# A change to a kernel

A Trainium2 kernel in raw Bass. Each change is traced through the code before it is run; then its result is given, and at the end why.

## The inputs

From the reference program:

~~~python
D_MODEL = 1024
BATCH = 1
SEQ = 256
DEPTH = 1
CHUNK = 64
N_MEM = 256
EPS = 1e-6
SB_HEADS = 8
SB_HEAD_DIM = 64
SB_WIDTH = SB_HEADS * SB_HEAD_DIM
SB_Q_BLOCK = 128
GDN_HEADS = 4
GDN_HEAD_DIM = 128
GDN_WIDTH = GDN_HEADS * GDN_HEAD_DIM
CONV_WIDTH = 4
X_HEADS = 4
X_HEAD_DIM = D_MODEL // X_HEADS
PEER_HEADS = 8
PEER_KEYS = 128
PEER_EXPERTS = PEER_KEYS * PEER_KEYS
PEER_TOPK = 16
PEER_QDIM = 256
PEER_TOKEN_BLOCK = 128
IN_SPLIT_SIZES = (SB_WIDTH, SB_WIDTH, SB_WIDTH, GDN_WIDTH, GDN_WIDTH, GDN_WIDTH, GDN_WIDTH,
                  GDN_HEADS, GDN_HEADS, D_MODEL, D_MODEL)
IN_COLS = 3 * SB_WIDTH + 4 * GDN_WIDTH + 2 * GDN_HEADS + 2 * D_MODEL
GLA_HEADS = 4
GLA_DK = 128
GLA_DV = 128
GLA_LOWRANK = 16
GLA_TAU = 16.0
GLA_QK = GLA_HEADS * GLA_DK
GLA_V = GLA_HEADS * GLA_DV
SGU_GROUPS = 4
SGU_GROUP_DIM = 128
SGU_BLOCK = 128
SGU_W = SGU_GROUPS * SGU_GROUP_DIM
PEER_DKEY = 256
PEER_NKEYS = 128
PEER_EXPERTS_2 = PEER_NKEYS * PEER_NKEYS
def setup_inputs(seed=0):
    out = dict(first_inputs(seed))
    for name, value in second_inputs(seed + 1).items():
        if name != "x":
            out[name + "_2"] = value
    return out
def setup_inputs(seed=0):
    import zlib
    import numpy as np
    out = dict(_drawn_inputs(seed))
    spreads = {}
    factors = {'g_cross': 3.327,
     'g_mem': 2.79,
     'gla_norm_g_2': 67.424,
     'sgu_ln_g_2': 154.462,
     'sgu_ln_b_2': 156.218,
     'sgu_b_2': 74.261,
     'g_peer': 3.065,
     'norm2_g_2': 21.175}
    for name, (base, spread) in spreads.items():
        noise = np.random.default_rng([zlib.crc32(name.encode()), seed]).standard_normal(out[name].shape)
        drawn = base * np.exp(spread * noise) if base else spread * noise
        out[name] = __import__('jax').numpy.asarray(drawn.astype(out[name].dtype))
    for name, factor in factors.items():
        out[name] = (out[name] * factor).astype(out[name].dtype)
    return out
~~~

## The kernel

This version passes the check below. Parts that the changes do not touch are left out, as marked.

~~~python
import numpy as np
import concourse.bass as bass
from concourse import mybir
from contextlib import ExitStack
F32 = mybir.dt.float32
F32R = mybir.dt.float32r
U32 = mybir.dt.uint32
ALU = mybir.AluOpType
ACT = mybir.ActivationFunctionType
AX = mybir.AxisListType
D = 1024
WR = 4
UR = 8
FD = 640
RAW_COLS = 512
# ... lines 16 to 21 stand in the diff
NEG = -1e30
(C_ID, C_L, C_UI, C_US, C_NLI, C_N1, C_NEG, C_M1, C_M1T, C_LC, C_SG, C_IOTA, C_END) = (
# ... lines 24 to 56 left out
        self.handle, self.by, self.count, self.values = handle, by, 0, {}
    def up(self, *step):
        self.count += self.by
        self.values[step] = self.count
        return self.handle, self.by
    def at(self, *step):
        return self.handle, self.values.get(step, 1) if Signal.counting else self.values[step]
    def now(self):
        return self.handle, self.count
class Ring:
# ... lines 67 to 78 left out
    def index(self, use):
        return (self.turn.get(use, 0) if Signal.counting else self.turn[use]) % len(self.places)
# ... lines 81 to 96 left out
    def wait_ge(self, *a):
        return self
    def then_inc(self, *a):
        return self
    def matmul(self, *a, **k):
        return self
# ... lines 103 to 114 left out
T_GATHER = {1: (351, 1.75), 2: (1268, 2.0)}
# ... lines 116 to 122 stand in the diff
LATER = 91
def dense_beat(l, c):
    return T_DENSE[l][0] + T_DENSE[l][1] * c
def dense_act(l, n):
    return dense_beat(l, 4 * n + 3) + 1
def gate_out(l, t, j):
    return T_GATE[l, t][0] + T_GATE[l, t][1] * (j + 1) + 1.4
# ... lines 130 to 146 left out
    return FIRST_SCORE[j] if (l, t) == (1, 0) else sel_beat(l, t, j) + (-4 if j else 5)
# ... lines 148 to 153 stand in the diff
        sb = lambda name, shape, dt=F32: ctx.enter_context(nc.sbuf_tensor(name, shape, dt))
# ... lines 155 to 159 left out
        VH, VL = sb("v_hi", [128, 2, D - RAW_COLS], F32R), sb("v_lo", [128, 2, D - RAW_COLS], F32R)
        SPARE = sb("spare_sb", [128, 4 * RAW_COLS])
        AB0 = sb("ab_sb", [128, 1024])
        BIG = sb("big_sb", [128, 32768])
        WSH, WSL = sb("wsm_hi", [128, 128], F32R), sb("wsm_lo", [128, 128], F32R)
        CST = sb("cst_sb", [128, C_END * 128])
        VEC = sb("vec_sb", [128, V_END])
        X = sb("x_sb", [128, 2, D])
        NT = sb("nt_sb", [128, 4096])
# ... lines 169 to 173 left out
        ROW = sb("row_sb", [128, D])
        SUB = sb("sub_sb", [128, 2, 256])
        SM = sb("sm_sb", [128, 420])
        with ExitStack() as early:
            GL = early.enter_context(nc.sbuf_tensor("g_lo", [128, 2, 256], F32R))
# ... lines 179 to 182 left out
        H = sb("h_sb", [128, 128])
        with ExitStack() as early:
            GH = early.enter_context(nc.sbuf_tensor("g_hi", [128, 2, 256], F32R))
        EF = sb("ef_sb", [128, 2, 2, 128])
        NP = ctx.enter_context(nc.psum_tensor("bank_n", [128, 1024], F32))
        banks = [NP[:, 0:512], NP[:, 512:1024]] + [ctx.enter_context(nc.psum_tensor(f"bank{i}", [128, 512], F32)) for i in range(2, 8)]
# ... lines 189 to 239 left out
        GM = BIG[:, :].rearrange("p (b c t) -> p b c t", b=2, c=128)
        UB = [BIG[:, i * D:(i + 1) * D] for i in range(UR)]
# ... lines 242 to 248 left out
        TN = [tb3, ta3]
# ... lines 250 to 257 stand in the diff
        LSL = [NT[:, 0:FD], CST[:, C_US * 128:C_US * 128 + FD], CST[:, C_US * 128 + FD:C_US * 128 + 2 * FD]] + [
            SPARE[:, i * FD:(i + 1) * FD] for i in range(3)]
        sums = [[banks[0], banks[1]], [banks[4], banks[5]]]
        total = [sums[0][0][:, 0:D - FD], [sums[1][0][:, :], sums[1][1][:, :]]]
# ... lines 262 to 276 left out
        x_in, mem_in, w_in, kq_in, mq_in, tq_in, sub_in, u_in, ut_in, v_in, low_in, out_in = slots = [
            [landing(f"{n}{i}") for i in range(k)] for n, k in (
                ("x_in", 2), ("mem_in", 2), ("w_in", WR), ("kq_in", 4), ("mq_in", 4), ("tq_in", 4), ("sub_in", 6), ("u_in", UR), ("ut_in", DR), ("v_in", 6), ("low_in", 6), ("out", 2))]
        ring_a, ring_b, ring_c, ring_m = Ring(banks[2:4]), Ring(banks[4:6]), Ring(banks[6:8]), Ring(banks[0:2])
# ... lines 281 to 307 left out
        pooled = lambda k: k % POOLDOT == 1
        def sync_program(e):
# ... lines 310 to 334 left out
            def weights():
# ... lines 336 to 338 left out
                def up(t, half_, beats):
                    for n in range(2):
                        yield beats[n]
                        chunk(("up", 1, t, half_, n), UP[1, half_] + n, (mix_p, "up", 1, t, half_, n))
# ... lines 343 to 387 left out
                    yield from query(1, h, b)
# ... lines 389 to 395 stand in the diff
                    chunk(("in2", n), 58 + n, (split_v, "lo", ("in2", n)))
                def up(t, h, n):
                    chunk(("up", 2, t, h, n), UP[2, h] + n, (mix_p, "up", 2, t, h, n))
# ... lines 399 to 414 left out
                e.wait_ge(*proj_p.at("mm", ("in2", 15)))
# ... lines 416 to 432 left out
            def rows():
                yield 119.5
# ... lines 435 to 444 stand in the diff
                e.dma_start(WLR, a["wlr"]).then_inc(*wlr_in.up("all"))
                e.dma_start(SGB, a["sgub"]).then_inc(*sgub_in.up("all"))
                yield 1077
                e.wait_ge(*sel_p.at("s", 1, 1, 3))
                e.dma_start(SUB[:, 0, :], a["subk2"]).then_inc(*subk2_in.up("all"))
                yield 1136
# ... lines 451 to 457 stand in the diff
                    n = subkey_place(t, h)
# ... lines 459 to 465 left out
                e.wait_ge(*proj_p.at("mm", ("mv", 3)))
                for h in range(2, 6):
                    load(0, h)
                for t, h, b in ((0, 6, FIRST_SEL[0] + 12), (1, 4, T_SEL[1, 1][0] + 10)):
                    yield b
                    e.wait_ge(*sel_p.at("s", 1, t, 0))
                    load(t, h)
                    load(t, h + 1)
            def dense(l):
                for c in range(128):
                    yield dense_beat(l, c - DR) + 0.2 if c >= DR else (352, 1250)[l - 1]
                    if c == 0:
                        e.wait_ge(*proj_p.at("mm", ("mv", 3) if l == 1 else ("in2", 15)))
                    if c >= DR:
                        e.wait_ge(*dense_p.at("c", l, c - DR))
# ... lines 481 to 490 stand in the diff
                        if s - 6 < 128 - TAIL:
                            e.wait_ge(*val_v.at("vl", l, s - 6))
                        e.wait_ge(*val_p.at("whole", l, s - 6))
                    lo_ = FD if ts == (0,) else 0
# ... lines 495 to 501 stand in the diff
                                    X[:, t, h * 512:(h + 1) * 512]).then_inc(*out_in[t].up(h))
            in_turn(first(), weights(), weights2(), rows(), subkeys(), dense(1), values(1), dense(2), values(2), store())
            for t in range(2):
                e.wait_ge(*out_in[t].at(1))
        def tensor_program(e):
# ... lines 507 to 587 left out
            def gdn(t):
# ... lines 589 to 720 left out
            def row(what, l, ring, place, beat):
                yield beat
                for h in range(2):
                    bk = take(ring, ("row", what, l, h), (row_a, what, l, h))
                    if h == 0:
                        e.wait_ge(*row_in.at(what, l))
                    e.matmul(bk[:, :], cm(C_UI)[0:1, :], place[0:1, h * 512:(h + 1) * 512], start=True, stop=True).then_inc(*row_p.up(what, l, h))
# ... lines 728 to 805 left out
            def mixer1(t):
                if t == 0:
                    yield from up(1, 0, 0, OSB[0], (169.4, 172.8), [stick_a.at("out", 0, 1)])
                    yield from up(1, 0, 1, OG[0], (176.2, 179.6), [gdn_v.at(0, "og")])
                    yield from square(("sq", 1), 0, 213, mix_v.at("mg", 1, 0, 1))
                else:
                    yield from up(1, 1, 0, OSB[1], (288, 291.4), [stick_a.at("out", 1, 1)])
                    yield from up(1, 1, 1, OG[1], (295, 298.4), [gdn_v.at(1, "og")])
                    yield from square(("sq", 1), 1, 302, mix_v.at("mg", 1, 1, 1))
                yield from cross(t)
# ... lines 816 to 820 left out
            def peer_norm(l, t):
                b = {(1, 0): 294, (1, 1): 292 + LATER, (2, 0): 1234, (2, 1): 1280}[l, t]
                yield from transposed(ring_a, ("peer", l), t, N[:, t, :], (b, b + 0.8), "n3", norm_a)
            def queries(l, t):
# ... lines 825 to 838 left out
            def scores(l, t):
# ... lines 840 to 852 left out
            def experts(l, t):
                yield T_GATE[l, 1][0] - 5 if t else T_GATE[l, t][0] - 6
                bk = take(ring_c, ("et", l, t), (gate_v, "eq", l, 1, 31) if t else (gate_a, "et", l, 0))
                e.wait_ge(*sel_v.at("er", l, t, 3))
                for w in range(2):
                    i = e.transpose(hs(bk, w), EF[:, t, w, :], ident)
                i.then_inc(*gate_p.up("et", l, t))
            def dense(l):
                for c in range(128):
                    yield dense_beat(l, c)
                    if c % 4 == 0:
                        bk = take(ring_b, ("h", l, c // 4), (dense_a, "h", l, c // 4))
                        if c == 0:
                            e.wait_ge(*norm_a.at("tab", "peer", l, 1, 1))
                    e.wait_ge(*ut_in[c % DR].at(l, c))
                    for k in range(8):
                        i = e.matmul(hs(bk, c % 4), UT[:, c % DR, k * 128:(k + 1) * 128], TN[1][:, k, :], start=k == 0, stop=k == 7)
                    i.then_inc(*dense_p.up("c", l, c))
            def gates(l, t):
# ... lines 872 to 877 left out
                else:
                    e.wait_ge(*dot_v.at("mu", l, 7))
                e.transpose(bk[:, 0:128], GATE[:, 1, :] if t else H[:, :], ident).then_inc(*gate_p.up("at", l, t))
                for j in range(32):
                    yield T + dt * j + 2
                    place = ab[j % len(ab)]
                    bk = take(ring_a, ("gm", l, t, j), (gate_v if t and groups_before(l, j) else gate_a, "gm", l, t, j))
                    e.wait_ge(*gate_a.at("sc", l, t, j))
                    for n in range(4):
# ... lines 887 to 895 stand in the diff
                        for x in range(2):
                            take(ring_b, ("sums", l, x), (fin_v, "fin", l, 1, 1))
                    yield T_VAL[l][0] + T_VAL[l][1] * s - 0.5
                    e.wait_ge(*v_in[vslot(s)].at(l, s))
                    if s == 0:
                        e.wait_ge(*gate_a.at("gm", l, 1, 31))
# ... lines 902 to 913 stand in the diff
                        if part == 0:
                            e.wait_ge(*val_a.at("gh", l, s))
                        else:
                            e.wait_ge(*val_v.at(("", "gl", "vl")[part], l, s))
                        for w, t in enumerate(ts):
                            i = e.matmul(total[1][1] if t else total[0], x[:, w, :], y[:, b, (0 if t else FD - RAW_COLS):],
                                         start=part == 0 and s == 0, stop=False)
                        if part:
                            i.then_inc(*val_p.up(f"p{part}", l, s))
# ... lines 923 to 1001 left out
            def sgu(t):
                yield (1129, 1196)[t]
                bk = take(ring_c, ("sgu", t), (sgu_v, t, "yb"))
# ... lines 1005 to 1008 left out
                for g in range(4):
                    e.matmul(hs(bk, g), hs(XC, g), hs(SWT, g), start=True, stop=False)
# ... lines 1011 to 1018 stand in the diff
                    row("final", 2, ring_c, ROW, T_VAL[2][0] + 20))
        def scalar_program(e):
# ... lines 1021 to 1024 left out
            def squares(step, src, beats, ready):
                for h in range(2):
                    yield beats[h]
                    for r in ready[h]:
                        e.wait_ge(*r)
                    if h == 0 and norm_a.count:
                        e.wait_ge(*norm_a.now())
                    act(half(JUNK, h), half(src, h), ACT.Square, accum_out=small(1, "sq", *step, h)).then_inc(*norm_a.up("sq", *step, h))
# ... lines 1033 to 1044 left out
            def norm_mem():
                for t in range(2):
                    yield from squares(("mem", t), MN[:, t, :], (22 + t, 22.3 + t), [[mem_in[t].at("mem")], []])
            def split_one(use, beat):
                yield beat
                (wh, wl), free = (ring_s2 if second(use) else ring_s).take(use, (proj_p, "mm", use))
                for f in free:
                    e.wait_ge(*f)
# ... lines 1053 to 1061 stand in the diff
                e.wait_ge(*wsm_in.at("all"))
                copy(WSH[:, 0:64], WSM).then_inc(*split_a.up("wsm", 1))
# ... lines 1064 to 1147 left out
            def gdn(t):
# ... lines 1149 to 1250 left out
            def row(what, l, place, beat):
                yield beat
                for h in range(2):
                    e.wait_ge(*row_p.at(what, l, h))
                    copy(half(place, h), ring_c.place(("row", what, l, h))[:, :]).then_inc(*row_a.up(what, l, h))
            def mixer1(t):
# ... lines 1257 to 1286 left out
            def peer_norm(l, t):
# ... lines 1288 to 1300 left out
            def queries(l, t):
                for j in range(4):
                    yield turned_beat(l, t, j)
                    e.wait_ge(*sel_p.at("q", l, t, 2 * j + 1))
                    if j or t:
                        e.wait_ge(*sel_p.at("s", l, *((t, j - 1) if j else (0, 3))))
                    elif l == 2:
                        e.wait_ge(*sgu_p.at(1))
                    copy(SW[:, 0:512], ring_c.place(("q", l, t, j))[:, :]).then_inc(*sel_a.up("qt", l, t, j))
            def softmax(l, t):
                for j in range(4):
                    yield sel_beat(l, t, j) + 23
                    F = SV[:, j % 2, :]
                    e.wait_ge(*sel_v.at("nb", l, t, j))
                    for h in range(2):
                        act(GATE[:, t, j * 32 + h * 16:j * 32 + (h + 1) * 16], F[:, 192 + 16 * h:208 + 16 * h], ACT.Exp,
                            bias=F[:, 224 + h:225 + h], accum_out=F[:, 226 + h:227 + h]).then_inc(*sel_a.up("ge", l, t, j, h))
            def experts(l):
# ... lines 1319 to 1330 left out
            def dense(l):
# ... lines 1332 to 1349 left out
            def gates(l, t):
# ... lines 1351 to 1358 left out
                copy(GATE[:, t, :], ring_c.place(("at", l, t))[:, 0:128]).then_inc(*gate_a.up("at", l, t))
                e.wait_ge(*gate_a.now())
                def place_out(j):
                    done = groups_before(l, j) if t else 0
                    part = lying(l, done)[1]
                    if j == 0:
                        e.wait_ge(*sel_p.at("q", l, 1, 7))
                    if done < 32:
                        e.wait_ge(*gate_p.at("mm", l, t, j))
                        copy(GM[:, t, part, 4 * j:4 * j + 4], by_chunk(ring_a.place(("gm", l, t, j))[:, :])[:, part, :]).then_inc(*gate_a.up("gm", l, t, j))
                for j in range(32):
                    yield T + dt * j + 1
                    place = ab[j % len(ab)]
                    e.wait_ge(*gate_v.at("eq", l, t, j))
                    for n in range(4):
                        i = copy(hs(place, n), hs(place, n), GATE[:, t, 4 * j + n:4 * j + n + 1])
                    i.then_inc(*gate_a.up("sc", l, t, j))
                    if j:
                        yield gate_out(l, t, j - 1)
                        place_out(j - 1)
# ... lines 1379 to 1385 stand in the diff
                    if s > 1:
                        e.wait_ge(*val_p.at("p1", l, s - 2))
                        e.wait_ge(*val_v.at("vl", l, s - 2))
                    elif s == 0:
                        e.wait_ge(*dense_p.at("c", l, 127))
                    copy(VH[:, b, :], VSL[vslot(s)][:, RAW_COLS:D]).then_inc(*val_a.up("vh", l, s))
# ... lines 1392 to 1406 stand in the diff
                    yield from squares(("n2", t), X[:, t, :], (b, b + 0.6), [[norm_v.at("fin", 1, t, h)] for h in range(2)])
                    yield from hi(norm_a, ("n2",), T2[t], t, (1049.5 + 34 * t, 1050 + 34 * t), [norm_v.at("tab", "n2", t, h) for h in range(2)])
            def keys():
                for t in range(2):
                    for n in range(4):
                        yield ((1055, 1058.5, 1076.5, 1080), (1087.5, 1091, 1094.3, 1097.7))[t][n]
                        dst = (K2 if n < 2 else V2)[t][:, n % 2 * 256:n % 2 * 256 + 256]
                        bk = (ring_a if n < 2 else ring_b).place(("kv", n))
                        e.wait_ge(*kv_p.at("kv", n, t))
                        copy(dst, bk[:, t * 256:(t + 1) * 256]).then_inc(*kv_a.up(n, t))
# ... lines 1417 to 1437 left out
            def gla(t):
# ... lines 1439 to 1462 left out
                if t == 0:
                    yield at(1121)
                    e.wait_ge(*gla_p.at(t, "kv", 0))
                    copy(ST2, ring_c.place(("gla", t, "kv", 0))[:, :]).then_inc(*gla_a.up(t, "st", 0))
# ... lines 1467 to 1474 left out
            def sgu(t):
                yield (1122.5, 1189.5)[t]
                e.wait_ge(*sgu_v.at(t, "xc"))
# ... lines 1478 to 1484 stand in the diff
                    final(2, 0), final(2, 1))
        def vector_program(e):
            def tt(out, x, y, op):
                return e.tensor_tensor(out, x, y, op)
            def ts(out, x, s1, op0, s2=None, op1=None):
                return e.tensor_scalar(out, x, s1, s2, op0, op1) if op1 is not None else e.tensor_scalar(out, x, s1, None, op0)
            def stt(out, x, s, y, op0, op1):
                return e.scalar_tensor_tensor(out, x, s, y, op0, op1)
            def mean(step, beats):
# ... lines 1494 to 1496 left out
                ts(s0, s0, D * EPS, ALU.add).then_inc(*norm_v.up("s0", *step))
# ... lines 1498 to 1500 left out
                ts(m, s1, s0, ALU.add, 1.0 / D, ALU.mult).then_inc(*norm_v.up("ms", *step))
# ... lines 1502 to 1594 left out
            def gdn(t):
# ... lines 1596 to 1733 left out
            def mixer1(t):
# ... lines 1735 to 1742 left out
                for n in range(2):
# ... lines 1744 to 1754 left out
                    for h in (2 * n, 2 * n + 1):
                        ts(PP[t][:, h, :], PP[t][:, h, :], rc[:, h:h + 1], ALU.mult).then_inc(*cross_v.up("pn", t, h))
# ... lines 1757 to 1762 left out
            def weighted(what, l, t, dst, beats):
                for h in range(2):
                    yield beats[h]
                    if h == 0:
                        e.wait_ge(*norm_g.at(what, l, t))
                        e.wait_ge(*row_a.at("peer" if what == "peer" else "final", l, 1))
                    stt(half(dst, h), half(X[:, t, :], h), small(1, "r", what, l, t), half(ROW, h), ALU.mult, ALU.mult).then_inc(
                        *norm_v.up("n3" if what == "peer" else "fin", *(("peer",) if what == "peer" else ()), l, t, h))
            def peer_norm(l, t):
                b = {(1, 0): 288.6, (1, 1): 288.6 + LATER, (2, 0): 1232, (2, 1): 1278}[l, t]
# ... lines 1773 to 1779 stand in the diff
                S2 = SW[:, 512:1024]
# ... lines 1781 to 1783 left out
                for j in range(4):
# ... lines 1785 to 1794 left out
                    for v in range(4):
                        yield beat(v)
                        if v == 0:
                            e.wait_ge(*sel_p.at("s", l, t, j))
# ... lines 1799 to 1875 left out
            def experts(l):
                T, dt = T_DOT[l]
                for k in range(128):
                    g = UB[k % UR]
                    yield T + dt * k
                    if not pooled(k):
                        if k == 0:
                            e.wait_ge(*norm_a.at("np", l, 1))
                        e.wait_ge(*u_in[k % UR].at(l, k))
                        e.tensor_tensor_reduce(g, g, NP[:, :], 1.0, 0.0, ALU.mult, ALU.add, H[:, k:k + 1]).then_inc(*dot_v.up("dot", l, k))
            def weights(l):
                T, dt = T_DOT[l]
                for k in range(15, 128, 16):
                    yield T + dt * min(k + 9, 131)
                    hb = H[:, k - 15:k + 1]
                    e.wait_ge(*dot_a.at("act", l, k // 16))
                    e.wait_ge(*sel_v.at("gf", l, 0, k // 32))
                    tt(hb, hb, GATE[:, 0, k - 15:k + 1], ALU.mult).then_inc(*dot_v.up("mu", l, k // 16))
            def gates(l, t):
# ... lines 1895 to 1906 left out
                for j in range(32):
# ... lines 1908 to 1913 left out
                    elif j == 0:
                        e.wait_ge(*(gate_p.at("mm", l, 1, 31) if t == 0 else proj_p.at("mm", ("mv", 3) if l == 1 else ("in2", 15))))
                    tt(place.rearrange("p (w j c) -> p w j c", w=2, j=4), io.unsqueeze(1).unsqueeze(1).broadcast_to([128, 2, 4, 128]),
                       which[:, :, 4 * j:4 * j + 4].unsqueeze(3).broadcast_to([128, 2, 4, 128]), ALU.is_equal).then_inc(*gate_v.up("eq", l, t, j))
# ... lines 1918 to 1924 left out
            def dense(l):
                for n in range(32):
                    done, p = gates_before(l, n), dense_place(l, n)
                    yield dense_act(l, n) + (6 if l == 1 else 2.5)
                    if done:
                        e.wait_ge(*gate_a.at("gm", l, 1, done - 1))
                        e.wait_ge(*dense_a.at("h", l, n))
                        x = GM[:, 1, 4 * p:4 * p + 4, 0:4 * done]
                        tt(x, x, HB[n % 4][:, :, 0:4 * done], ALU.mult).then_inc(*dense_v.up("w", l, n))
# ... lines 1934 to 1946 stand in the diff
                    gh, gl = [x[:, b, 0:n * 128].rearrange("p (a t) -> p a t", a=n) for x in (GH, GL)]
                    e.wait_ge(*val_a.at("gh", l, s))
                    tt(gl, gs, f32(gh), ALU.subtract).then_inc(*val_v.up("gl", l, s))
# ... lines 1950 to 1960 stand in the diff
                yield 965
                e.wait_ge(*val_v.now())
# ... lines 1963 to 1965 left out
                tt(r4(SWT), r4(SWT), cm4(C_SG), ALU.mult).then_inc(*sgu_v.up("mask"))
# ... lines 1967 to 1972 stand in the diff
            def gla(t):
# ... lines 1974 to 1979 left out
                stt(s1, s1, 0.0, s0, ALU.min, ALU.subtract).then_inc(*gla_v.up(t, "la"))
# ... lines 1981 to 2018 left out
            def sgu(t):
# ... lines 2020 to 2029 left out
                ts(sm, sm, -1.0 / 512, ALU.mult).then_inc(*sgu_v.up(t, "mean"))
                e.wait_ge(*sgu_v.now())
                ts(XC, SV2[t], sm, ALU.add).then_inc(*sgu_v.up(t, "xc"))
                yield b + 5
                e.wait_ge(*sgu_a.at(t))
                ts(m, ss, 1.0 / 512, ALU.mult, EPS, ALU.add).then_inc(*sgu_v.up(t, "m"))
# ... lines 2036 to 2039 left out
                stt(XC, XC, r, LNR[:, 0:512], ALU.mult, ALU.mult).then_inc(*sgu_v.up(t, "xr"))
                e.wait_ge(*sgu_v.now())
                tt(XC, XC, LNR[:, 512:1024], ALU.add).then_inc(*sgu_v.up(t, "vn"))
# ... lines 2043 to 2046 left out
                else:
# ... lines 2048 to 2054 stand in the diff
        def gpsimd_program(e):
            def root(out, x, n):
                return e.tensor_tensor(out, x, vec(V_MHALF) if n == 1 else vec(V_MHALF).broadcast_to([128, n]), ALU.pow)
            def rstd(step, beat):
                yield beat
                e.wait_ge(*norm_v.at("ms", *step))
                root(small(1, "r", *step), small(1, "ms", *step), 1).then_inc(*norm_g.up(*step))
            def norms():
                yield 5.5
                e.wait_ge(*vec_in.at("all"))
                yield from rstd(("x", 0), 6)
                yield from rstd(("x", 1), 7)
                yield from rstd(("mem", 0), 24)
                yield from rstd(("mem", 1), 31)
                yield from rstd(("cross", 0), 229)
# ... lines 2070 to 2083 stand in the diff
                root(small(8, "r8", t), small(8, "ss", t), 8).then_inc(*gdn_g.up(t, "r8"))
                yield gdn_beat(t, 152.4)
                e.wait_ge(*gdn_v.at(t, "f2"))
                root(small(4, "fac", t), small(4, "fac", t), 4).then_inc(*gdn_g.up(t, "fac"))
            def gather(out, table, k):
                return e.indirect_dma_start(out, None, table, bass.IndirectOffsetOnAxis(ap=IDX[:, k:k + 1], axis=0))
            def rows(l):
                T, dt = T_GATHER[l]
                for k in range(128):
# ... lines 2093 to 2095 left out
                    if k == 0:
                        e.wait_ge(*proj_p.at("mm", ("mv", 3) if l == 1 else ("in2", 15)))
                    if l == 2 and k in (0, 2):
                        e.wait_ge(*mix_p.at("sq", 2, 1, k // 2))
                    if k >= UR:
                        e.wait_ge(*(dot_a if pooled(k - UR) else dot_v).at("dot", l, k - UR))
                    gather(UB[k % UR], a[f"u{l}"], k).then_inc(*u_in[k % UR].up(l, k))
            def dots(l):
                T, dt = T_GATHER[l]
                for k in range(1, 128, POOLDOT):
                    yield T + dt * (k + 6) + 0.9
                    if k == 1:
# ... lines 2108 to 2114 stand in the diff
                        e.wait_ge(*dot_v.at("mu", l, 7))
                    if n >= LOWS + 6:
                        e.wait_ge(*low_v.at(l, n - 6))
                    elif n == LOWS + 3:
                        e.wait_ge(*dense_p.at("c", l, 127))
                    elif 3 <= n < LOWS + 3:
                        e.wait_ge(*low_v.at(l, n - 3))
                    gather(LSL[low_slot(n)], a[f"vl{l}"], n).then_inc(*low_in[low_slot(n)].up(l, n))
# ... lines 2123 to 2157 left out
def lay_out(i):
# ... lines 2159 to 2176 left out
    chunked = lambda u: u.reshape(128, 128, 8, 128).transpose(1, 3, 2, 0).reshape(128, 128, 1024)
# ... lines 2178 to 2197 left out
    out = {
# ... lines 2199 to 2201 left out
        "subk1": f("peer_subkeys")[0].transpose(0, 3, 1, 2).reshape(8, 128, 256),
# ... lines 2203 to 2209 stand in the diff
def kernel(**inputs):
# ... lines 2211 to 2215 left out
    aps["out"] = nc.dram_tensor("out_0_dram", (256, D), F32, kind="ExternalOutput").ap()
# ... lines 2217 to 2219 left out
~~~

## The check

Each version is built for the chip and then run in the instruction-level simulator with its race detector on. The run must end, and the outputs must be finite and agree with the reference within bounds. A version can fail by a data race, a semaphore race, a deadlock, NaN or inf, wrong values, a read of memory that it has not written, or a refusal by the build. The simulator fills memory that was never written with NaN and refuses most reads of bytes that still belong to an earlier tile. The race detector takes semaphore waits and drains, with what follows from them, as order. Queue order serves between TensorE's matmuls and transposes, except in the row-tile case below; on another engine it does not order a compute instruction's write after an earlier compute instruction's read, whatever the distance. It also counts as data races, when nothing orders them, two engines on one PSUM bank and 32-partition quadrant, reads included; two matmuls from different row tiles of one tiling mode into one bank and quadrant; and two Pool instructions in which different Q7 cores both read or both write the same 16 partitions, the cores being counted from each operand's start partition. A wait on an engine's compute instruction covers its earlier compute instructions. Most reads of SBUF or PSUM bytes last written under another tensor's name are refused, padding included.

## Change 1, to the kernel above

~~~diff
--- before.py
+++ after.py
@@ -16,6 +16,7 @@
 DR = 4
 TAIL = 8
 POOLDOT = 3
+FULL = (1,)
 P_NORM2, P_STICK1, P_GDN1 = -1, 6, 4
 P_TILE1 = ((0, 0), (1, 0))
 EPS = 1e-6
@@ -116,7 +117,9 @@
 T_DOT = {1: (359, 1.75), 2: (1282, 2.0)}
 T_DENSE = {1: (396, 2.05), 2: (1290, 2.4)}
 T_GATE = {(1, 0): (598, 1.7), (1, 1): (510, 1.7), (2, 0): (1545, 1.7), (2, 1): (1470.3, 1.7)}
-T_VAL = {1: (768, 2.1), 2: (1713, 2.4)}
+T_VAL = {1: (768, 2.1, 2.85), 2: (1713, 2.4, 3.2)}
+T_ROW = {1: (590, 4.6), 2: (1536, 4.6)}
+EARLY = 38
 T_LOW = {1: (600, 2.3), 2: (1547, 2.3)}
 LOWS = 24
 LOW_PACE = 1.15
@@ -148,6 +151,8 @@
 def low_slot(n):
     return n % 3 if n < LOWS else (n - LOWS) % 6
 def low_beat(l, n):
+    if l in FULL:
+        return T_ROW[l][0] + T_ROW[l][1] * n if n < EARLY else T_VAL[l][0] + T_VAL[l][2] * (n - EARLY)
     return T_LOW[l][0] + T_LOW[l][1] * n if n < LOWS else T_VAL[l][0] + T_VAL[l][1] * LOW_PACE * (n - LOWS)
 def build(nc, a):
     with ExitStack() as ctx:
@@ -250,8 +255,11 @@
         XS2, T2 = [B2(5120, 1024), B2(2048, 1024)], [k8(B2(3072, 1024)), k8(B2(4096, 1024))]
         GLU = {1: ACT.Gelu, 2: ACT.Gelu_apprx_tanh}
         CORD = list(range(64, 128)) + list(range(64))
-        STEPS = [(c, (0, 1)) for c in CORD[:-TAIL]] + [(c, (t,)) for t in range(2) for c in CORD[-TAIL:]]
-        LAST = (127, 127 + TAIL)
+        BOTH = [(c, (0, 1)) for c in CORD[:-TAIL]] + [(c, (t,)) for t in range(2) for c in CORD[-TAIL:]]
+        steps = lambda l: [(c, (1,)) for c in CORD] if l in FULL else BOTH
+        last = lambda l, t: 127 + TAIL * (t == 1 and l not in FULL)
+        gated = lambda l: (1,) if l in FULL else (0, 1)
+        step_of = lambda l, c: CORD.index(c)
         VSL = [SW[:, 0:D], SW[:, D:2 * D]] + [NT[:, o:o + D] for o in (3072, 1024, 2048)] + [AB0[:, :]]
         vslot = lambda s: s % 6
         HB = [NT[:, o:o + 512].rearrange("p (c t) -> p c t", c=4) for o in (1024, 1536, 3072, 3584)]
@@ -389,7 +397,10 @@
             def weights2():
                 for n in range(4):
                     yield 860 + 32 * n
-                    e.wait_ge(*val_v.at("gl", 1, STEPS.index((79 + 16 * n, (0, 1)))))
+                    if 1 in FULL:
+                        e.wait_ge(*sel_p.at("q", 1, 1, 7))
+                    else:
+                        e.wait_ge(*val_v.at("gl", 1, step_of(1, 79 + 16 * n)))
                     chunk(("kv", n), 54 + n, (kv_p, "kv", n, 1))
                 for n in range(16):
                     yield 1085 + 3.4 * n if n < 4 else (1097, 1102, 1113, 1119, 1126, 1133, 1139, 1146, 1154, 1159, 1165, 1171)[n - 4]
@@ -435,10 +446,10 @@
                 e.wait_ge(*stick_a.at("out", 0, 1))
                 e.dma_start(ROW[0:1, :], a["rows"][R_PEER:R_PEER + 1, :]).then_inc(*row_in.up("peer", 1))
                 yield T_VAL[1][0] + 10
-                e.wait_ge(*gate_p.at("mm", 1, 0, 31))
+                e.wait_ge(*gate_p.at("mm", 1, gated(1)[0], 31))
                 e.dma_start(ROW[0:1, :], a["rows"][R_FINAL:R_FINAL + 1, :]).then_inc(*row_in.up("final", 1))
                 yield 960
-                e.wait_ge(*val_p.at("p1", 1, STEPS.index((127, (0, 1)))))
+                e.wait_ge(*val_p.at("p1", 1, step_of(1, 127)))
                 e.dma_start(LNR[0:1, :], a["rows"][R_LN:R_LN + 1, :]).then_inc(*row_in.up("ln", 1))
                 e.dma_start(SWT, a["sguw"]).then_inc(*sguw_in.up("all"))
                 e.dma_start(GUP, a["gup"]).then_inc(*gup_in.up("all"))
@@ -451,7 +462,7 @@
                 e.wait_ge(*norm_v.at("fin", 1, 1, 1))
                 e.dma_start(ROW[0:1, :], a["rows"][R_NORM2:R_NORM2 + 1, :]).then_inc(*row_in.up("peer", 2))
                 yield T_VAL[2][0] + 10
-                e.wait_ge(*gate_p.at("mm", 2, 0, 31))
+                e.wait_ge(*gate_p.at("mm", 2, gated(2)[0], 31))
                 e.dma_start(ROW[0:1, :], a["rows"][R_FINAL2:R_FINAL2 + 1, :]).then_inc(*row_in.up("final", 2))
             def subkeys():
                 def load(t, h):
@@ -481,10 +492,10 @@
                     e.dma_start(UT[:, c % DR, :], a[f"ut{l}"][4 * dense_place(l, c // 4) + c % 4]).then_inc(*ut_in[c % DR].up(l, c))
             def values(l):
                 table = a[f"v{l}"]
-                for s, (c, ts) in enumerate(STEPS):
-                    yield max(dense_beat(l, 125), gate_out(l, 0, 30)) + s if s < 6 else T_VAL[l][0] + T_VAL[l][1] * (s - 5)
+                for s, (c, ts) in enumerate(steps(l)):
+                    yield max(dense_beat(l, 125), gate_out(l, gated(l)[0], 30)) + s if s < 6 else T_VAL[l][0] + T_VAL[l][1] * (s - 5)
                     if s < 2 or s == 5:
-                        e.wait_ge(*gate_p.at("mm", l, 0, 31))
+                        e.wait_ge(*gate_p.at("mm", l, gated(l)[0], 31))
                     elif s < 5:
                         e.wait_ge(*(dense_v.at("w", l, 31) if s < 4 else dense_p.at("c", l, 127)))
                     else:
@@ -495,7 +506,7 @@
                     e.dma_start(VSL[vslot(s)][:, lo_:D], table[c, :, lo_:D]).then_inc(*v_in[vslot(s)].up(l, s))
             def store():
                 for t in range(2):
-                    yield T_VAL[2][0] + T_VAL[2][1] * LAST[t] + 10
+                    yield T_VAL[2][0] + T_VAL[2][1] * last(2, t) + 10
                     for h in range(2):
                         e.wait_ge(*norm_v.at("fin", 2, t, h))
                         e.dma_start(a["out"][t * 128:(t + 1) * 128, h * 512:(h + 1) * 512],
@@ -887,9 +898,10 @@
                         i = e.matmul(hs(bk, n), hs(place, n), hs(place, 4 + n), start=True, stop=True)
                     i.then_inc(*gate_p.up("mm", l, t, j))
             def values(l):
-                for s, (c, ts) in enumerate(STEPS):
+                for s, (c, ts) in enumerate(steps(l)):
                     b = s % 2
                     n = len(ts)
+                    whole = s >= 128 - TAIL
                     gh, gl = [x[:, b, 0:n * 128].rearrange("p (a t) -> p a t", a=n) for x in (GH, GL)]
                     if s == 0:
                         yield T_VAL[l][0]
@@ -902,12 +914,12 @@
                         e.wait_ge(*gate_v.at("gm", l, 1, 31))
                         e.wait_ge(*dense_v.at("w", l, 31))
                     if 1 in ts:
-                        i = e.matmul(total[1][0], GM[:, 1, c, :], VSL[vslot(s)][:, 0:RAW_COLS], start=s == 0, stop=s == LAST[1])
-                    if n == 1:
+                        i = e.matmul(total[1][0], GM[:, 1, c, :], VSL[vslot(s)][:, 0:RAW_COLS], start=s == 0, stop=s == last(l, 1))
+                    if whole:
                         i = e.matmul(total[1][1] if 1 in ts else total[0], GM[:, ts[0], c, :], VSL[vslot(s)][:, (RAW_COLS if 1 in ts else FD):D],
-                                     start=False, stop=s == LAST[ts[0]])
+                                     start=False, stop=s == last(l, ts[0]))
                     i.then_inc(*val_p.up("whole", l, s))
-                    if n == 1:
+                    if whole:
                         continue
                     for part, (x, y) in enumerate(((gh, VH), (gl, VH), (gh, VL))):
                         yield T_VAL[l][0] + T_VAL[l][1] * s + 0.6 * part
@@ -1011,8 +1023,8 @@
                     i = e.matmul(hs(bk, g), cm(C_UI)[0:1, :], hs(SGB, g), start=False, stop=True)
                 i.then_inc(*sgu_p.up(t))
             in_turn(norm_x(), norm_mem(), proj(), gdn(0), stick(0), row("peer", 1, ring_c, ROW, 124), mixer1(0), memory(), stick(1),
-                    peer_norm(1, 0), gdn(1), queries(1, 0), scores(1, 0), mixer1(1), experts(1, 0), peer_norm(1, 1), queries(1, 1), scores(1, 1),
-                    dense(1), experts(1, 1), gates(1, 1), gates(1, 0), values(1), row("final", 1, ring_c, ROW, T_VAL[1][0] + 20),
+                    peer_norm(1, 0), gdn(1), queries(1, 0), scores(1, 0), mixer1(1), peer_norm(1, 1), queries(1, 1), scores(1, 1),
+                    dense(1), experts(1, 1), gates(1, 1), values(1), row("final", 1, ring_c, ROW, T_VAL[1][0] + 20),
                     row("ln", 1, ring_c, LNR, 970), norm_2(), keys(), proj2(), gla(0), sgu(0), gla(1), sgu(1),
                     row("peer", 2, ring_c, ROW, 1161), mixer2(0), mixer2(1), peer_norm(2, 0), queries(2, 0), scores(2, 0), experts(2, 0),
                     peer_norm(2, 1), queries(2, 1), scores(2, 1), dense(2), experts(2, 1), gates(2, 1), gates(2, 0), values(2),
@@ -1053,9 +1065,9 @@
                 w, landed = weight(use)
                 e.wait_ge(*landed)
                 if use == ("in2", 0):
-                    e.wait_ge(*val_v.at("gl", 1, STEPS.index((55, (0, 1)))))
+                    e.wait_ge(*(low_v.at(1, 127) if 1 in FULL else val_v.at("gl", 1, step_of(1, 55))))
                 elif use == ("in2", 1):
-                    e.wait_ge(*val_p.at("whole", 1, LAST[1]))
+                    e.wait_ge(*val_p.at("whole", 1, last(1, 1)))
                 copy(wh, w).then_inc(*split_a.up("hi", use))
             def splits():
                 yield 7.5
@@ -1379,7 +1391,7 @@
                 yield gate_out(l, t, 31)
                 place_out(31)
             def values(l):
-                for s, (c, ts) in enumerate(STEPS[:128 - TAIL]):
+                for s, (c, ts) in enumerate(steps(l)[:128 - TAIL]):
                     b, n = s % 2, len(ts)
                     yield T_VAL[l][0] + T_VAL[l][1] * s - (5 if s < 3 else 2)
                     e.wait_ge(*v_in[vslot(s)].at(l, s))
@@ -1392,15 +1404,18 @@
                     yield T_VAL[l][0] + T_VAL[l][1] * s - (1 if s else 0.5)
                     if s == 0:
                         e.wait_ge(*dense_v.at("w", l, 31))
-                        e.wait_ge(*gate_a.at("gm", l, 0, 31))
-                        e.wait_ge(*gate_v.at("eq", l, 0, 31))
+                        e.wait_ge(*(gate_v.at("gm", l, 1, 31) if l in FULL else gate_a.at("gm", l, 0, 31)))
+                        e.wait_ge(*(gate_p.at("et", l, 1) if l in FULL else gate_v.at("eq", l, 0, 31)))
                     if s > 1:
                         e.wait_ge(*val_p.at("p2", l, s - 2))
                     gs = GM[:, ts[0]:ts[-1] + 1, c, :]
                     copy(GH[:, b, 0:n * 128].rearrange("p (a t) -> p a t", a=n), gs).then_inc(*val_a.up("gh", l, s))
             def final(l, t):
-                b = T_VAL[l][0] + T_VAL[l][1] * LAST[t] + 4.5
-                yield from squares(("fin", l, t), X[:, t, :], (b, b + 0.4), [[fin_v.at("fin", l, 1, 0) if t else low_v.at(l, 127)], [fin_v.at("fin", l, t, t)]])
+                b = T_VAL[l][0] + T_VAL[l][1] * last(l, t) + 4.5
+                if t == 0 and l in FULL:
+                    b = low_beat(l, 127) + 8
+                yield from squares(("fin", l, t), X[:, t, :], (b, b + 0.4), [[fin_v.at("fin", l, 1, 0) if t else low_v.at(l, 127)],
+                                                                             [fin_v.at("fin", l, 1, 1) if t else low_v.at(l, 127) if l in FULL else fin_v.at("fin", l, 0, 0)]])
             def norm_2():
                 for t in range(2):
                     b = 1043.5 + 34 * t
@@ -1478,7 +1493,7 @@
                 act(SW[:, 512:1024], SW[:, 0:512], ACT.Square, accum_out=small(1, "sss", t)).then_inc(*sgu_a.up(t))
             in_turn(norm_x(), splits(), norm_mem(), proj(), silus(), betas(), gdn(0), stick(0), row("peer", 1, ROW, 126), mixer1(0), memory_hi(),
                     memory(), stick(1), gdn(1), peer_norm(1, 0), mixer1(1), queries(1, 0), softmax(1, 0), experts(1), peer_norm(1, 1),
-                    queries(1, 1), softmax(1, 1), dense(1), gates(1, 1), gates(1, 0), values(1), row("final", 1, ROW, T_VAL[1][0] + 21),
+                    queries(1, 1), softmax(1, 1), dense(1), gates(1, 1), values(1), row("final", 1, ROW, T_VAL[1][0] + 21),
                     row("ln", 1, LNR, 971), final(1, 0), final(1, 1), norm_2(), keys(), proj2(), gla(0), sgu(0), gla(1), sgu(1),
                     row("peer", 2, ROW, 1162), peer_norm(2, 0), queries(2, 0), softmax(2, 0), experts(2), peer_norm(2, 1),
                     queries(2, 1), softmax(2, 1), dense(2), gates(2, 1), gates(2, 0), values(2), row("final", 2, ROW, T_VAL[2][0] + 21),
@@ -1773,7 +1788,9 @@
                 yield from mean(("peer", l, t), (b, b + 0.8))
                 yield from weighted("peer", l, t, N[:, t, :], (b + 2.4, b + 3))
             def final(l, t):
-                b = T_VAL[l][0] + T_VAL[l][1] * LAST[t] + 5
+                b = T_VAL[l][0] + T_VAL[l][1] * last(l, t) + 5
+                if t == 0 and l in FULL:
+                    b = low_beat(l, 127) + 8.5
                 yield from mean(("fin", l, t), (b, b + 0.8))
                 yield from weighted("fin", l, t, X[:, t, :], (b + 2.4, b + 3))
             def select(l, t):
@@ -1934,13 +1951,18 @@
             def lows(l):
                 for n in range(128):
                     yield low_beat(l, n) + 6
-                    dst = X[:, 0, 0:FD]
+                    dst = X[:, 0, :] if l in FULL else X[:, 0, 0:FD]
                     if n:
                         e.wait_ge(*low_v.at(l, n - 1))
-                    e.wait_ge(*low_in[low_slot(n)].at(l, n))
-                    stt(dst, LSL[low_slot(n)], H[:, n:n + 1], dst, ALU.mult, ALU.add).then_inc(*low_v.up(l, n))
+                    if l in FULL:
+                        if n % 16 == 0:
+                            e.wait_ge(*dot_v.at("mu", l, n // 16))
+                        e.wait_ge(*u_in[n % UR].at(l, 128 + n))
+                    else:
+                        e.wait_ge(*low_in[low_slot(n)].at(l, n))
+                    stt(dst, UB[n % UR] if l in FULL else LSL[low_slot(n)], H[:, n:n + 1], dst, ALU.mult, ALU.add).then_inc(*low_v.up(l, n))
             def values(l):
-                for s, (c, ts_) in enumerate(STEPS[:128 - TAIL]):
+                for s, (c, ts_) in enumerate(steps(l)[:128 - TAIL]):
                     b, n = s % 2, len(ts_)
                     yield T_VAL[l][0] + T_VAL[l][1] * s - 0.4
                     gs = GM[:, ts_[0]:ts_[-1] + 1, c, :]
@@ -1950,11 +1972,13 @@
                     yield T_VAL[l][0] + T_VAL[l][1] * s
                     tt(VL[:, b, :], VSL[vslot(s)][:, RAW_COLS:D], f32(VH[:, b, :]), ALU.subtract).then_inc(*val_v.up("vl", l, s))
             def sums_out(l, t):
+                if t == 0 and l in FULL:
+                    return
                 for m, (n0, n1) in enumerate(((0, RAW_COLS), (RAW_COLS, D)) if t else ((FD, D),)):
-                    yield T_VAL[l][0] + T_VAL[l][1] * LAST[t] + 3.2 + 0.5 * m
+                    yield T_VAL[l][0] + T_VAL[l][1] * last(l, t) + 3.2 + 0.5 * m
                     if t == 0:
                         e.wait_ge(*low_v.now())
-                    e.wait_ge(*val_p.at("whole", l, LAST[t]))
+                    e.wait_ge(*val_p.at("whole", l, last(l, t)))
                     xs = X[:, t, n0:n1]
                     tt(xs, xs, total[1][m] if t else total[0], ALU.add).then_inc(*fin_v.up("fin", l, t, m))
             def norm_2():
@@ -1967,6 +1991,8 @@
                 for t in range(2):
                     b = 1044.5 + 34 * t
                     yield from mean(("n2", t), (b, b + 0.8))
+                    if t == 0 and 1 in FULL:
+                        e.wait_ge(*val_p.at("whole", 1, last(1, 1)))
                     yield from scaled(("n2", t), XS2[t], X[:, t, :], (b + 2, b + 2.4))
                     yield from gained(("n2", t), T2[t], ring_c, V_N1, (b + 3.6, b + 4.4))
                     yield from lo(norm_v, norm_a, ("n2",), T2[t], t, (b + 5.7, b + 6.3))
@@ -2048,7 +2074,7 @@
                     e.wait_ge(*gla_v.at(1, "kd"))
                 tt(Y2[t][:, 512:1024], ring_c.place(("sgu", t))[:, :], SUT[t], ALU.mult).then_inc(*sgu_v.up(t, "yb"))
             in_turn(norm_x(0), norm_x(1), splits(), norm_mem(), conv(), betas(), gdn(0), stick(0), mixer1(0), memory_lo(), stick(1), gdn(1), peer_norm(1, 0),
-                    experts(1), weights(1), select(1, 0), mixer1(1), peer_norm(1, 1), select(1, 1), gates(1, 1), dense(1), gates(1, 0), lows(1),
+                    experts(1), weights(1), select(1, 0), mixer1(1), peer_norm(1, 1), select(1, 1), gates(1, 1), dense(1), lows(1),
                     values(1), sums_out(1, 0), sums_out(1, 1), final(1, 0), final(1, 1), norm_2(), gla(0), sgu(0), gla(1), sgu(1),
                     mixer2(0), mixer2(1), peer_norm(2, 0), experts(2), weights(2), select(2, 0), peer_norm(2, 1), select(2, 1), gates(2, 1), dense(2), gates(2, 0),
                     lows(2), values(2), sums_out(2, 0), sums_out(2, 1), final(2, 0), final(2, 1))
@@ -2070,14 +2096,14 @@
                 yield from rstd(("peer", 1, 0), 290.5)
                 yield from rstd(("cross", 1), 229 + LATER)
                 yield from rstd(("peer", 1, 1), 290.5 + LATER)
-                yield from rstd(("fin", 1, 0), 1042.5)
+                yield from rstd(("fin", 1, 0), low_beat(1, 127) + 9)
+                yield from rstd(("fin", 1, 1), T_VAL[1][0] + T_VAL[1][1] * last(1, 1) + 6)
                 yield from rstd(("n2", 0), 1046)
-                yield from rstd(("fin", 1, 1), 1077.5)
                 yield from rstd(("n2", 1), 1080)
                 yield from rstd(("peer", 2, 0), 1233.5)
                 yield from rstd(("peer", 2, 1), 1279.5)
-                yield from rstd(("fin", 2, 0), T_VAL[2][0] + T_VAL[2][1] * LAST[0] + 6)
-                yield from rstd(("fin", 2, 1), T_VAL[2][0] + T_VAL[2][1] * LAST[1] + 6)
+                yield from rstd(("fin", 2, 0), T_VAL[2][0] + T_VAL[2][1] * last(2, 0) + 6)
+                yield from rstd(("fin", 2, 1), T_VAL[2][0] + T_VAL[2][1] * last(2, 1) + 6)
             def gdn(t):
                 yield gdn_beat(t, 67.2)
                 e.wait_ge(*gdn_v.at(t, "a1"))
@@ -2108,7 +2134,18 @@
                         e.wait_ge(*norm_v.at("n3", "peer", l, 0, 1))
                     e.wait_ge(*u_in[k % UR].at(l, k))
                     e.tensor_tensor(UB[k % UR], UB[k % UR], N[:, 0, :], ALU.mult).then_inc(*dot_g.up("dot", l, k))
+            def value_rows(l):
+                for n in range(128):
+                    yield low_beat(l, n)
+                    if n < UR:
+                        e.wait_ge(*(dot_a if pooled(128 + n - UR) else dot_v).at("dot", l, 128 + n - UR))
+                    else:
+                        e.wait_ge(*low_v.at(l, n - UR))
+                    gather(UB[n % UR], a[f"vl{l}"], n).then_inc(*u_in[n % UR].up(l, 128 + n))
             def lows(l):
+                if l in FULL:
+                    yield from value_rows(l)
+                    return
                 for n in range(128):
                     yield low_beat(l, n)
                     if n == 0:
@@ -2203,7 +2240,7 @@
         "subk2": np.concatenate([f("peer_k1_2")[0].T, f("peer_k2_2")[0].T], axis=1),
         "sguw": f("sgu_w_2")[0].transpose(2, 0, 1).reshape(128, 512),
         "sgub": f("sgu_b_2")[0].reshape(1, 512),
-        "u1": f("peer_u")[0], "ut1": chunked(f("peer_u")[0]), "vl1": f("peer_v")[0][:, :FD], "v1": f("peer_v")[0].reshape(128, 128, D).transpose(1, 0, 2),
+        "u1": f("peer_u")[0], "ut1": chunked(f("peer_u")[0]), "vl1": f("peer_v")[0], "v1": f("peer_v")[0].reshape(128, 128, D).transpose(1, 0, 2),
         "u2": f("peer_u_2")[0], "ut2": chunked(f("peer_u_2")[0]), "vl2": f("peer_v_2")[0][:, :FD], "v2": f("peer_v_2")[0].reshape(128, 128, D).transpose(1, 0, 2),
     }
     return {k: np.ascontiguousarray(v) for k, v in out.items()}
~~~

### Trace

1. Hunks in order.
- `FULL = (1,)`; `T_VAL` gains a third number; `T_ROW`, `EARLY` and a branch in `low_beat` are new.
- `STEPS`/`LAST` become `steps(l)`, `last(l, t)`, `gated(l)`, `step_of`.
- Sync: kv chunks wait on `sel_p`; the row, table and value loads wait on `gated(1)[0]` = 1; `store` reads `last(2, t)`.
- Tensor: `whole = s >= 120` replaces `n == 1`; `experts(1, 0)` and `gates(1, 0)` leave.
- Scalar: waits change for `("in2", 0)`, for `GH` at s = 0 and in `final`; `gates(1, 0)` leaves.
- Vector: `lows` covers 1024 columns from `UB`; `sums_out(1, 0)` returns at once; `norm_2` gains a wait; `gates(1, 0)` leaves.
- Pool: `rstd` order changes; `value_rows` gathers into `UB` on `u_in`.
- Host: `vl1` keeps all 1024 columns.

2. Layout. `GM` is `BIG` as (2, 128, 128), so t=0 is columns 0..16383 and t=1 is 16384..32767. `UB` is 8 x 1024 = columns 0..8191, which is t=0, c 0..63. In layer 1 only `GM[:, 1]` is now written and read, since `steps(1)` has ts = (1,). No overlap between `UB` and live `GM`.

3. Pool slots. n=0 writes UB[0] after `dot_v` of 120; n=1 waits on k=121, and 121 % 3 == 1, so `dot_a`, which follows Pool's in-place product. n=7 waits on k=127, also pooled. n=8 waits `low_v.at(1, 0)`; n=127 waits low 119. Each slot index matches, as 128 % 8 = 0. `u_in[n % 8]` rises by its `by` after the previous use is consumed, so no wait can be met by another gather's increments. The Trainium skill demands one semaphore per in-flight slot; this holds.

4. Does Pool's queue lock? The last dot product is issued at beat 351 + 1.75*133 + 0.9 = 584.7; value rows begin at 590. `dot_a` of 127 therefore needs nothing behind the gathers. Vector low n sits at `low_beat + 6`; gather n+8 needs low n, low n needs gather n. No cycle.

5. Vector `lows`. n=0 at 596 waits `dot_v` mu 0; n=112 waits mu 7, issued near 588. `H[:, n]` is covered by mu n//16. All operands of the stt are fp32 in SBUF, the tensors [128, 1024]. The next n waits `low_v` n-1, so the in-place X chain is ordered. Older reads of X[:, 0] (peer norm) precede NP and the dots, hence mu. The sum over 128 selected rows with weight H gives the complete value for block 0; columns 640..1023 previously came from `total[0]`. Values agree.

6. Values on TensorE, l=1. s=0: GM[:,1,64] into total[1][0] with start; part 0 starts total[1][1]; `x[:, 0, :]` by `y[:, b, 0:]`, 128 by 512. Middle s=63: c=127, no start. s=120..127: c=56..63, `whole` true, second matmul on columns 512..1023 with start False. Stop falls at s=127 = `last(1, 1)`. Vector and Scalar run s=0..119, the same split. Each c is added once in each half. Layer 2 has n==1 exactly for s >= 120, so its branch is unchanged.

7. Removed `gates(1, 0)` took a tensor wait on mu 7. Does anything lose its order? `GH` (2048 bytes) is released before `EF` (2048 bytes), so they can share bytes. GH at s=0 waits `dense_v` w 31, a Vector instruction near 663, later than every selection write and mu; and `gate_p` et 1 1, the last tensor read of EF. Closed by those two waits. GL may share bytes with whatever lines 179-182 allocate, which are left out. Vector has itself waited only mu 0..2 by beat 768, yet its GL write waits `val_a` gh of s=0, which followed w 31, covering mu 3..7. That closes Vector's own write after read.

8. NP/bank 0 dots: tensor waits `dense_v` w 31 at s=0, covering the earlier Vector reads. total[0] is untouched in layer 1.

9. Value landings. SW and AB0 wait mm 1 1 31, which follows sc 31, eq 31 and all selection. NT slots keep w 31 and c 127. JUNK's place is left out; the h=0 half was already written after `low_v` 127 alone. The h=1 half formerly waited `fin` 1 0 0, after whole 127, and now waits `low_v` 127. Nothing printed puts JUNK over a buffer that whole 127 frees.

10. kv chunks. The old waits at c = 79, 95, 111, 127 point at four blocks of 2048 columns; which half of BIG is not printed. If t=0, that is 8192..16383, clear of UB and no longer GM. If it were t=1, loading at 860 could hit GM early; but the old `gl` wait did not cover the tensor's "whole" read of GM[:, 1, c], so the passing version fits t=0. Earlier users are closed by q 1 1 7, which depends on the second block's whole mixer; it is also the wait that `place_out` takes before its first copy into `GM`.

11. Table loads at 960 wait p1 at `step_of(1, 127)` = 63. p1 follows gh, gl and whole of c 64..127. With t=0's upper half held by kv, these fit t=1's upper half. Closed on printed evidence, though their addresses are omitted.

12. Split `("in2", 0)` waits `low_v` 127: all UB reads done, and the gathers before them. The low half on Vector follows the high half. `("in2", 1)` waits whole 127. `norm_2` writing XS2 waits the same; `sums_out(1, 1)` has already passed it.

13. Final order. Block 0: squares 1029.65, mean 1030.15, rstd 1030.65, weighted 1032.55. Block 1: sums 1037.9, squares 1039.2, mean 1039.7, rstd 1040.7. Then n2 at 1043.5 upward. All three engines hold the same order, and both squares of block 0 need `low_v` 127 (1027.65). No circular wait.

14. Missing names: could a wait still ask for a removed step? `values[step]` would raise. Visible uses for l=1 of gate mm/gm/eq 1 0, fin 1 0 0, low_in 1 and steps above 127 are all rewritten. Ring releases recorded by the removed takes vanish with them. `gate_a` et 1 0 is asked for by the removed take. Left-out lines cannot be judged.

15. Layer 2 reuse: rows(2) waits in2 15, later than the split that waited low 127. IDX is rewritten after Vector has waited `u_in` up to use 255, which means all gathers completed. Host `vl1` rows of 1024 match UB's width.

16. Weighing: no printed line shows a fault. The riskiest access is the gather into UB while layer 2 buffers are prepared, closed by `low_v.at(1, 127)` before `("in2", 0)`; next is the kv load at 860. The remaining doubt lies in omitted addresses. The forecast is a pass.

Verdict before the run: it passes the check (chance of passing: 80 in 100).

### Result

The version passed the check. It also gave the right result on a Trainium2 chip.

## Why change 1 passed

A near version deadlocked:

~~~text
DeadlockException: Deadlock detected!
simulate(): machine quiescent with 26 timeline(s) still parked — deadlock:
  core 0 I-16838: parked on SemWait { wait: SyncWait { sync_type: semaphore, id: 101, ant_name: Some("norm_v"), wait_mode: sem_ge_imm, wait_value: Some(59), wait_reg: None }, receive_overhead_ns: 29 }
  core 0 I-2740: parked on SemWait { wait: SyncWait { sync_type: semaphore, id: 101, ant_name: Some("norm_v"), wait_mode: sem_ge_imm, wait_value: Some(58), wait_reg: None }, receive_overhead_ns: 35 }
[cut]
~~~

From that version to this one:

~~~diff
--- before.py
+++ after.py
@@ -2097,7 +2097,7 @@
                 yield from rstd(("cross", 1), 229 + LATER)
                 yield from rstd(("peer", 1, 1), 290.5 + LATER)
-                yield from rstd(("fin", 1, 0), 1042.5)
+                yield from rstd(("fin", 1, 0), low_beat(1, 127) + 9)
+                yield from rstd(("fin", 1, 1), T_VAL[1][0] + T_VAL[1][1] * last(1, 1) + 6)
                 yield from rstd(("n2", 0), 1046)
-                yield from rstd(("fin", 1, 1), 1077.5)
                 yield from rstd(("n2", 1), 1080)
                 yield from rstd(("peer", 2, 0), 1233.5)
~~~

The fragile place is the order of Pool's `rstd` instructions. With `last(1, 1)` now 127 instead of 135, Vector's block-1 mean moves from 768 + 283.5 + 5 = 1056.5 to 1039.7, ahead of the `("n2", 0)` mean at 1044.5.

In this version Pool takes `("fin", 1, 1)` at 1040.7 and `("n2", 0)` at 1046, the same order as Vector. `("fin", 1, 0)` comes first at 1030.65, after its mean at 1030.15.

The near version kept `rstd(("fin", 1, 1), 1077.5)` behind `rstd(("n2", 0), 1046)`. Pool then waits in order for `norm_v.at("ms", "n2", 0)`. Vector must first get past `weighted` for `("fin", 1, 1)`, which waits on `norm_g.at("fin", 1, 1)`, and that increment sits behind Pool's wait. This is a cycle.

The two printed parked waits, on `norm_v` for 59 and 58, fit this. The message does not name engines or steps and is cut, so the pair is likely rather than shown. In the kernel before the change the `("n2", 0)` mean preceded the one at 1056.5, so the old Pool order was right there.

The rule comes from the code: each engine issues in its program order, and a wait holds what follows. The chip run also gave the right result.

The trace in hindsight. Step 13 decided it: it lists the beats, which recount correctly, and finds the same order on the engines, though step 16 names the `UB` gather and the kv load as the riskiest places.

Step 7 is false in "Vector has itself waited only mu 0..2". From n = 1, `lows` waits `low_v.at(l, n - 1)`; low 0 (596) follows mu 7 (588.25) on Vector, so mu 7 is covered long before 768. The conclusion is unharmed. Step 1 is false for the table loads: the load at 960 waits `val_p.at("p1", 1, step_of(1, 127))`, as step 11 says, and not a `gated(1)[0]` step.

Steps 7, 9, 10, 11, 14 and 15 rest partly on left-out lines: the `GL` neighbours, the place of `JUNK`, the kv and table addresses, "whole mixer", other uses of removed steps, and the `IDX` writer. The pass settles these doubts for the simulator run.

To carry over. When a change shortens one phase and its beats sort the instructions of several engines, list each producer and consumer pair in the new order on both queues, including small helpers whose beat is a fixed number, such as `rstd`.
